# A change to a kernel

A Trainium2 kernel in Tile. Each change is traced through the code before it is run; then its result is given, and at the end why.

## The inputs

From the reference program:

~~~python
D_MODEL = 1024
BATCH = 1
SEQ = 1024
DEPTH = 1
DEC_BATCH = 1
DEC_SEQ = 32
PAST_LEN = 512
CHUNK = 64
HEAD_DIM = 64
N_HEADS_A = 8
BAND_CHUNKS_A = 8
REACH_A = BAND_CHUNKS_A * CHUNK
REL_CLIP_A = 128
N_HEADS_B = 8
N_KV_B = 2
GROUP_B = N_HEADS_B // N_KV_B
WINDOW_B = 128
BAND_CHUNKS_B = WINDOW_B // CHUNK
REACH_B = BAND_CHUNKS_B * CHUNK
N_BUCKETS = 32
T5_MAX_DIST = 128
WIDTH_A = N_HEADS_A * HEAD_DIM
WIDTH_B = N_HEADS_B * HEAD_DIM
KV_WIDTH_B = N_KV_B * HEAD_DIM
MIX_WIDTH = WIDTH_A + WIDTH_B
IN_WIDTH = 3 * WIDTH_A + WIDTH_B + 2 * KV_WIDTH_B
SPLITS = (WIDTH_A, 2 * WIDTH_A, 3 * WIDTH_A, 3 * WIDTH_A + WIDTH_B, 3 * WIDTH_A + WIDTH_B + KV_WIDTH_B)
D_FF = 2816
N_MOD = 9
FFN_RES = 0.5
EPS = 1e-6
SCALE = HEAD_DIM ** -0.5
NEG_INF = -1e30
kernel_name = "hybrid_streaming_encoder_step"
_drawn_inputs = setup_inputs
def setup_inputs(seed: int = 0) -> dict:
    key = jax.random.key(seed)
    ks = iter(jax.random.split(key, 32))
    def nrm(shape, s):
        return jax.random.normal(next(ks), shape, jnp.float32) * s
    la, lb = min(REACH_A, PAST_LEN), min(REACH_B, PAST_LEN)
    return {
        "x_prompt": nrm((BATCH, SEQ, D_MODEL), 1.0),
        "x_sample": nrm((DEC_BATCH, DEC_SEQ, D_MODEL), 1.0),
        "cache_a_k": nrm((DEPTH, DEC_BATCH, la, N_HEADS_A, HEAD_DIM), 1.0),
        "cache_a_v": nrm((DEPTH, DEC_BATCH, la, N_HEADS_A, HEAD_DIM), 1.0),
        "cache_b_k": nrm((DEPTH, DEC_BATCH, lb, N_KV_B, HEAD_DIM), 1.0),
        "cache_b_v": nrm((DEPTH, DEC_BATCH, lb, N_KV_B, HEAD_DIM), 1.0),
        "c_prompt": nrm((BATCH, D_MODEL), 1.0),
        "c_sample": nrm((DEC_BATCH, D_MODEL), 1.0),
        "w_mod": nrm((DEPTH, D_MODEL, N_MOD * D_MODEL), D_MODEL ** -0.5),
        "b_mod": nrm((DEPTH, N_MOD * D_MODEL), 0.02),
        "norm_gains": 1.0 + nrm((DEPTH, 6, D_MODEL), 0.05),
        "w1_gate": nrm((DEPTH, D_MODEL, D_FF), D_MODEL ** -0.5),
        "w1_up": nrm((DEPTH, D_MODEL, D_FF), D_MODEL ** -0.5),
        "w1_down": nrm((DEPTH, D_FF, D_MODEL), D_FF ** -0.5),
        "w_in": nrm((DEPTH, D_MODEL, IN_WIDTH), D_MODEL ** -0.5),
        "w_out": nrm((DEPTH, MIX_WIDTH, D_MODEL), MIX_WIDTH ** -0.5),
        "group_gains": 1.0 + nrm((DEPTH, MIX_WIDTH), 0.05),
        "rel_bias_a": nrm((DEPTH, N_HEADS_A, 2 * REL_CLIP_A + 1), 0.2),
        "t5_bias_table": nrm((N_HEADS_B, N_BUCKETS), 0.2),
        "sinks_b": nrm((DEPTH, N_HEADS_B), 1.0),
        "w2_gate": nrm((DEPTH, D_MODEL, D_FF), D_MODEL ** -0.5),
        "w2_up": nrm((DEPTH, D_MODEL, D_FF), D_MODEL ** -0.5),
        "w2_down": nrm((DEPTH, D_FF, D_MODEL), D_FF ** -0.5),
    }
def setup_inputs(seed=0):
    import zlib
    import numpy as np
    out = dict(_drawn_inputs(seed))
    spreads = {}
    factors = {'sinks_b': 8.0}
    for name, (base, spread) in spreads.items():
        noise = np.random.default_rng([zlib.crc32(name.encode()), seed]).standard_normal(out[name].shape)
        drawn = base * np.exp(spread * noise) if base else spread * noise
        out[name] = __import__('jax').numpy.asarray(drawn.astype(out[name].dtype))
    for name, factor in factors.items():
        out[name] = (out[name] * factor).astype(out[name].dtype)
    return out
~~~

## The kernel

This version passes the check below. Parts that the changes do not touch are left out, as marked.

~~~python
from contextlib import ExitStack
import concourse.bass as bass
import concourse.tile as tile
from concourse import mybir
from concourse._compat import with_exitstack
F32 = mybir.dt.float32
F32R = mybir.dt.float32r
I32 = mybir.dt.int32
AF = mybir.ActivationFunctionType
OP = mybir.AluOpType
AX = mybir.AxisListType
PSUM = bass.MemoryType.PSUM
DRAM = bass.MemoryType.DRAM
D = 1024
KT = D // 128
DFF = 2816
NF = DFF // 128
SEQ = 1024
# ... lines 19 to 22 left out
NEG = -1e30
TB = [(0, 384), (384, 384), (768, 288)]
SEGS = [[(0, 384, 0)], [(0, 384, 0)], [(0, 256, 0), (256, 288, 1)]]
T5_RANGES = [(-255, -91, 15), (-90, -64, 14), (-63, -46, 13), (-45, -32, 12), (-31, -23, 11),
             (-22, -16, 10), (-15, -12, 9), (-11, -8, 8), (-7, -7, 7), (-6, -6, 6), (-5, -5, 5),
# ... lines 28 to 34 stand in the diff
POOL_ADDS = (1, 2)
GN1 = 55
SC = (1, 3)
SCB = 1
JN = (1, 3)
# ... lines 40 to 45 left out
GNP = (0,)
PB = (1, 1, 1)
XFIRST = True
XAT = 99
INORDER = True
# ... lines 51 to 64 stand in the diff
KB = 0
SPLIT = "vav"
LEAD_B = 2
MANUAL = False
WAIT = 3
# ... lines 70 to 75 stand in the diff
@with_exitstack
def encoder_step(ctx: ExitStack, tc, x_prompt, x_sample, cache_a_k, cache_a_v, cache_b_k, cache_b_v,
                 c_prompt, c_sample, w_mod, b_mod, norm_gains, w1_gate, w1_up, w1_down, w_in, w_out,
                 group_gains, rel_bias_a, t5_bias_table, sinks_b, w2_gate, w2_up, w2_down,
                 y_prompt, y_sample, nak_p, nav_p, nbk_p, nbv_p, nak_s, nav_s, nbk_s, nbv_s):
    nc = tc.nc
    te, ve, ae, ge, dma = nc.tensor, nc.vector, nc.scalar, nc.gpsimd, nc.sync
    consts = ctx.enter_context(tc.tile_pool(name="consts", bufs=1))
    upool = ctx.enter_context(tc.tile_pool(name="upool", bufs=1))
    hpool = ctx.enter_context(tc.tile_pool(name="hpool", bufs=5))
    small = ctx.enter_context(tc.tile_pool(name="small", bufs=4))
    ps2 = ctx.enter_context(tc.tile_pool(name="ps2", bufs=2, space=PSUM))
# ... lines 88 to 90 left out
    phase, pools = ctx.enter_context(ExitStack()), {}
    def open_pools(name, **sizes):
        phase.close()
        pools.clear()
        for tag, bufs in sizes.items():
            pools[tag] = phase.enter_context(tc.tile_pool(name=name + tag, bufs=bufs, reuse_waits="tile"))
    def t_tile(tag, shape, name, dt=F32):
        return pools[tag].tile(shape, dt, name=name, tag=tag)
    def u_tile(tb, name, dt):
        if tb < 2:
            return upool.tile([128, KT, 384], dt, name=name, tag="u", bufs=6)
        return upool.tile([128, KT, 288], dt, name=name, tag="v", bufs=3)
    def g_tile(shape, name, dt=F32):
        return t_tile("g", shape, name, dt)
    def h_tile(shape, name, dt=F32):
        return hpool.tile(shape, dt, name=name, tag="h")
    def s_tile(shape, name, dt=F32):
        return t_tile("s", shape, name, dt)
    def p2(name, shape=(128, 2, 512)):
        return ps2.tile(list(shape), F32, name=name, tag="p2")
    def pc(name, shape=(128, 512)):
        return psc.tile(list(shape), F32, name=name, tag="pc")
    def p1(name, shape=(128, 512)):
        return ps1.tile(list(shape), F32, name=name, tag="p1")
# ... lines 115 to 117 left out
        in_order.enter_context(tc.manual_schedule(engines={mybir.EngineType.SP}))
    def load_x(tb):
        t0, w = TB[tb]
        n = w // 128
        if tb < 2:
            X = upool.tile([128, 3, D], F32, name="X", tag="u", bufs=6)
        else:
            X = upool.tile([128, 2, D], F32, name="X2", tag="v", bufs=3)
# ... lines 126 to 135 left out
    ge.iota(jp, pattern=[[1, 128]], base=0, channel_multiplier=-1)
    ident = consts.tile([128, 128], F32, name="ident")
    ve.tensor_scalar(ident, jp, 0.0, None, op0=OP.is_equal)
    ones = consts.tile([128, 1], F32, name="ones")
# ... lines 140 to 156 left out
    modT = consts.tile([128, 2, 72], F32, name="modT")
# ... lines 158 to 161 left out
    def mod_chunk(n):
        raws, k = [], 0
        for tag, nk in MODS[n]:
            r = t_tile(tag, [128, nk, 512], "wm")
# ... lines 166 to 171 left out
        pm = p1("pm")
        for kk in range(2):
# ... lines 174 to 179 left out
        pt = p1("pmt", (128, 4, 128))
# ... lines 181 to 183 left out
        ve.tensor_reduce(modT[:, :, cs], pt.rearrange("p b (g j) -> p j b g", g=4)[:, 0:2],
                         axis=AX.X, op=OP.add)
        coefs(4 * n, 4 * n + 4)
    def coefs(first, last):
        for seg in range(first // 8, (last + 7) // 8):
            lo, hi = max(first, 8 * seg), min(last, 8 * seg + 8)
            cs, ks, n = slice(lo, hi), slice(lo - 8 * seg, hi - 8 * seg), hi - lo
            ve.tensor_tensor(modT[:, :, cs], modT[:, :, cs],
                             cst[:, None, cs].to_broadcast([128, 2, n]), op=OP.add)
            sub, kind = divmod(seg, 3)
            if kind == 1:
                ve.scalar_tensor_tensor(acoef[:, sub, :, ks], modT[:, :, cs], 1.0,
                                        gain(2 * sub)[:, None, ks].to_broadcast([128, 2, n]),
                                        op0=OP.add, op1=OP.mult)
            elif kind == 2:
# ... lines 199 to 233 stand in the diff
        dma.dma_start(ta, rel_bias_a[0])
        ua = s_tile([8, 384], "ua")
        ve.memset(ua[:, 0:128], 0.0)
        ve.tensor_scalar(ua[:, 128:384], ta[:, 0:256], ta[:, 0:1], None, op0=OP.subtract)
        tt = s_tile([8, 32], "tt")
        dma.dma_start(tt, t5_bias_table)
        yield
        ubt = s_tile([8, 384], "ubt")
        for lo, hi, b in T5_RANGES:
            ve.tensor_copy(ubt[:, lo + 255:hi + 256], tt[:, b:b + 1].to_broadcast([8, hi - lo + 1]))
        ve.memset(ubt[:, 383:384], 0.0)
        rows = {}
        for kind, u in (("A", ua), ("B", ubt)):
            rows[kind] = dram.tile([8, 384], F32, name="rows_" + kind)
            dma.dma_start(rows[kind], u)
            ub[kind] = dram.tile([8, 128, 384], F32, name="skew_" + kind)
        yield
        for kind in "BA":
            for h in range(8):
                yield
                dma.dma_start(ub[kind][h], rows[kind][h:h + 1, :].to_broadcast([128, 384]))
                yield
        sk = consts.tile([128, 8], F32, name="sk")
        dma.dma_start(sk, bass.AP(tensor=sinks_b.tensor, offset=sinks_b.offset, ap=[[0, 128], [1, 8]]))
        sks = consts.tile([64, 4], F32, name="sks")
        for h in range(2):
            dma.dma_start(sks[32 * h:32 * h + 32], bass.AP(tensor=sinks_b.tensor, offset=sinks_b.offset + h,
                                                          ap=[[0, 32], [2, 4]]))
        nsk = consts.tile([128, 8], F32, name="nsk")
        ve.tensor_scalar(nsk, sk, -1.0, None, op0=OP.mult)
        ub["sk"], ub["sks"], ub["nsk"] = sk, sks, nsk
# ... lines 265 to 268 left out
        dma.dma_start(b, bass.AP(tensor=t.tensor, offset=off, ap=[[383, 128], [128 * 384, 2], [1, 256]]))
# ... lines 270 to 306 left out
        for _ in range(3):
# ... lines 308 to 313 left out
    def sumsq(src, kts, w, bank, ends, fold=True):
# ... lines 315 to 317 left out
        behind = []
        def add_up(sq, first, last):
            halves = (0,) if fold else (0, 1)
# ... lines 321 to 324 left out
        acc, first = None, True
        for c in range(n):
# ... lines 327 to 329 left out
            if fold:
# ... lines 331 to 335 left out
                acc = sq
            if behind:
                add_up(*behind.pop())
            if c in ends or not fold:
                behind.append((sq, first, c == n - 1))
                acc, first = None, False
# ... lines 342 to 357 left out
    def mean_rstd(src, kts, w, scale, ends, bank=None):
        bank = bank or pc
        pss = yield from sumsq(src, kts, w, bank, ends)
        y = rstd_cols(pss, w, scale)
        for _ in range(waits[0]):
            yield
        pr = bank("pr")
        for j, (c0, m) in enumerate(token_cols(w)):
            te.matmul(pr[:, c0:c0 + m], y[:m, j:j + 1].to_broadcast([m, 128]), ident[:m, :m], start=True, stop=True)
        yield
        return pr
    def norm_h(x, tb, j, H, ahead=0):
# ... lines 370 to 376 stand in the diff
        else:
            vs = [u_tile(tb, name, F32R) for name in ("h_hi", "h_lo")]
            hi, lo = [[v[:, k, :] for k in range(KT)] for v in vs]
            H[tb] = hi, lo, None
        def scaled(c, gated):
            n = h_tile([128, 2, 384], "n")
# ... lines 383 to 395 left out
        for c in range(KT // 2):
            n = ns[c] if ns else scaled(c, True)
            yield
            for q in range(2):
                k = 2 * c + q
                for a, b, st in SEGS[tb]:
                    sh = modT[:, st, 24 * j + k:24 * j + k + 1]
                    z = n[:, q, a:b]
                    if ns:
                        ac = acoef[:, j, st, k:k + 1]
                        ae.activation(hi[k][:, a:b], z, AF.Identity, bias=sh, scale=ac)
                        ve.tensor_scalar(z, z, ac, sh, op0=OP.mult, op1=OP.add)
# ... lines 408 to 414 stand in the diff
                            ge.tensor_tensor(lo[k][:, a:b], z, hi[k][:, a:b], op=OP.subtract)
            yield
    xs_dram = [[dram.tile([128, KT, TB[tb][1]], F32, name=f"xs{i}{tb}") for tb in range(3)] for i in range(3)]
    def resid(f, tb, j):
        w = TB[tb][1]
        r = yield from mean_rstd(f, range(KT), w, 1.0 / D, JR)
        for c in range(KT // 2):
            s = slice(2 * c, 2 * c + 2)
            x = h_tile([128, 2, 384], "xr")
            dma.dma_start(x[:, :, :w], xs_dram[j][tb][:, s, :])
# ... lines 425 to 435 left out
    def step(n):
        for _ in range(n):
            while side:
                turn[0] += 1
                i = turn[0] % min(ABREAST, len(side))
                try:
                    next(side[i])
                    break
                except StopIteration:
                    side.pop(i)
# ... lines 446 to 448 left out
    done = set()
    def begin(key, gen, first=False):
        side.insert(0 if first else len(side), marked(key, gen))
    def marked(key, gen):
        yield from gen
        done.add(key)
    def need(key):
        while key not in done:
            step(1)
    def between(f, tb, j, H):
# ... lines 459 to 468 stand in the diff
            self.r = []
            for d in range(2):
                r = t_tile("r", [128, 4, 256], "raw")
                dma.dma_start(r, wm[0, 512 * d:512 * d + 512, 256 * gi:256 * gi + 256]
                              .rearrange("(k p) n -> p k n", p=128))
                self.r.append(r)
            self.a = {f"A{f + 1}{d + 1}": self.r[d][:, :, 128 * f:128 * f + 128] for f in range(2) for d in range(2)}
            self.done, self.places = {}, []
        def of(self, name):
            a = self.a
            if name not in a:
                x, y, op = {"S1": ("A21", "A22", OP.add), "S2": ("S1", "A11", OP.subtract),
                            "S3": ("A11", "A21", OP.subtract), "S4": ("A12", "S2", OP.subtract)}[name]
                x, y = self.of(x), self.of(y)
# ... lines 483 to 575 stand in the diff
            stages += [(r, "g"), *held, (r, "u"), (r, "d")]
        def load(i):
            if i >= len(stages) or stages[i] in loaded:
                return
# ... lines 580 to 603 stand in the diff
                if (r, f, tb) not in sl:
                    sl[r, f, tb] = s_tile([128, 384], "sl")[:, :w]
                ae.activation(sl[r, f, tb], src, AF.Silu)
                return
            v = sl[r, f, tb]
# ... lines 609 to 646 stand in the diff
                if what == "g":
                    sl[r, f, tb] = v[name]
# ... lines 649 to 668 stand in the diff
                elif name == "S3":
                    plus(v["s"], "b", "s")
                    plus(temp("c", 1, 1), "d", "s")
                    made(r, what, 1, 1, v["c"])
# ... lines 673 to 685 stand in the diff
            if mp == 0:
                owns[tb] = tb not in begun
                begun.add(tb)
                if owns[tb]:
                    F[tb] = facc(tb)
                if r == final[tb]:
                    if key_out != "y" or tb == 1:
                        finish()
                    owns[tb, "own"] = marked((key_out, tb), after(tb))
            ps = p2("dn")
            for s in range(2):
                k = 2 * mp + s
                for q in range(2):
                    g, (h, l) = gs[r, q, tb], m.w[q, k // 4]
                    te.matmul(ps[:, s, :w], h[:, k % 4, :], g[:, 0, :w], start=q == 0, stop=False)
                    te.matmul(ps[:, s, :w], h[:, k % 4, :], g[:, 1, :w], start=False, stop=False)
                    te.matmul(ps[:, s, :w], l[:, k % 4, :], g[:, 0, :w], start=False, stop=q == 1)
            o = F[tb][:, 2 * mp:2 * mp + 2, :]
            if owns[tb]:
                ae.activation(o, ps[:, :, :w], AF.Copy)
            else:
# ... lines 707 to 713 stand in the diff
        yield
        load(1)
# ... lines 716 to 766 stand in the diff
    XT, H1 = [None] * 3, [None] * 3
    def transpose_x(tb, X, xs):
        xt = XT[tb] = u_tile(tb, "xt", F32)
        for i, (t, c0, n) in enumerate(token_tiles(tb)):
            src = xs if t == SEQ else X[:, i, :]
            pt = p2("pt", (128, KT, 128))
            for k in range(KT):
                te.transpose(pt[:, k, :n], src[:n, 128 * k:128 * k + 128], ident[:n, :n])
            for hf in range(2):
                (ae.copy if hf else ve.tensor_copy)(xt[:, 4 * hf:4 * hf + 4, c0:c0 + n], pt[:, 4 * hf:4 * hf + 4, :n])
            yield
    def start(tb):
        if tb not in XIN:
            XIN[tb] = load_x(tb)
        yield from transpose_x(tb, *XIN[tb])
        yield from norm_h(XT[tb], tb, 0, H1, 0 if tb else 4)
        if tb == 2:
            for t in range(3):
# ... lines 785 to 797 stand in the diff
            next(first)
        elif o == "n":
            for said in first:
                if said == "ahead":
                    break
        elif o == "w":
            next(ffn1)
        elif o == "y":
# ... lines 806 to 809 left out
    for tb in range(3):
        begin(("h1", tb), start(tb) if tb else first)
    for _ in ffn1:
        pass
    def v_proj(ws, vt, vs):
        def piece(t, c0, n):
            tb = next(b for b in range(3) if t < sum(TB[b]) or b == 2)
            ps = p1("pv")
            hi, lo, _ = H2[tb]
            for k in range(KT):
                wt, kk = ws[k // 4], k % 4
# ... lines 821 to 829 left out
    def qk_proj(w, dst, dst_s, scale):
        def piece(tb):
            t0, wd = TB[tb]
            hi, lo, _ = H2[tb]
            ps = p1("pq")
# ... lines 835 to 845 left out
        for _ in gen:
# ... lines 847 to 870 left out
    class TileA:
        def __init__(self, p, i):
            self.p, self.i = p, i
            self.k0 = max(0, i - 4)
            self.L = (i + 1 - self.k0) * 128
            self.P, self.PT = [None, None], [None, None]
# ... lines 877 to 883 left out
        def qk(self, h):
            p, i, k0, L = self.p, self.i, self.k0, self.L
            KQ = kqa[p][0]
# ... lines 887 to 925 left out
        def __init__(self, p, i):
            self.p, self.i = p, i
            self.k0 = max(0, i - 1)
            self.nt = i + 1 - self.k0
# ... lines 930 to 985 left out
        def __init__(self, kind, p):
            self.kind, self.p = kind, p
            self.Lc = PAST if kind == "A" else WIN_B
# ... lines 989 to 1057 left out
        piece = start_qb(p, w)
        for tb in range(3):
# ... lines 1060 to 1074 left out
        piece = start_va(g, ws)
        for tb in range(3):
# ... lines 1077 to 1084 left out
    def flow_ka(p, w):
        KQ = t_tile("w", [128, 2, 1024], "KQ", F32)
        KQs = pools["m"].tile([128, 2, DEC], F32, name="KQs", bufs=3)
        kqa[p] = (KQ, KQs)
        piece = qk_proj(w, KQ[:, 0, :], KQs[:, 0, :], 1.0)
        for tb in range(3):
# ... lines 1091 to 1093 left out
        piece = qk_proj(w, KQ[:, 1, :], KQs[:, 1, :], 0.125)
        for tb in range(3):
# ... lines 1096 to 1115 left out
            prep[kind, p] = {"bias": bias, "bias_s": bias_tiles(kind, p, bias)}
# ... lines 1117 to 1121 left out
        bias = aux[:, 0].rearrange("p (h a) b -> p h (a b)", h=2)
        kc = t_tile("r", [128, 512], "kc", F32)
        prep[kind, p] = {"bias": bias, "bias_s": bias_tiles(kind, p, bias), "kc": kc, "cv": cv}
# ... lines 1125 to 1174 left out
    for tb in range(3):
# ... lines 1176 to 1197 left out
    tiles, opens = [], {}
# ... lines 1199 to 1201 left out
        tiles += [(TileB if kind == "B" else TileA)(p, i) for i in range(8)]
    for _, p, i in sorted((i + LAG * (p - 2) + (0 if i < 0 else 0), p, i) for p in (2, 3) for i in range(-1, 8)):
        if i < 0:
            opens[len(tiles)] = [("A", p)]
        tiles.append(TileA(p, i) if i >= 0 else TileS("A", p))
    whole = [max(n for n, t in enumerate(tiles) if isinstance(t, TileA) and t.i // 3 == tb) for tb in range(3)]
    ready = set()
    def flow(units):
        loaded = [primed.pop() if primed else units[0][1]()]
        for i, (key, load, run_) in enumerate(units):
# ... lines 1212 to 1250 left out
        tb, m = outs.pop(0)
# ... lines 1252 to 1259 left out
        ps = p1("wo")
# ... lines 1261 to 1280 left out
        for key in opens.get(n, []):
            while key not in ready:
                budget -= next(now, 0)
        while preps and n in opens:
# ... lines 1285 to 1294 left out
    todo = []
    for t in range(N):
        at = max(-1, t - lead(t))
# ... lines 1298 to 1307 left out
    with tc.manual_schedule(engines={mybir.EngineType.PE}) if MANUAL else ExitStack():
# ... lines 1309 to 1349 left out
    F3 = [None] * 3
    XP = {}
    def tokens_first(tb):
        xp = upool.tile([128, 3, KT, 128], F32, name="xp", tag="u", bufs=6)
        for i, (t, c0, n) in enumerate(token_tiles(tb)):
            xt = XP[tb, i] = xp[:, i]
            xr = t_tile("r", [128, KT, 128], "raw", F32)
            dma.dma_start(xr[:, :, :n], xs_dram[2][tb][:, :, c0:c0 + n])
            yield
            for hf in range(2):
                pt = p1("px", (128, 4, 128))
                for k in range(4):
                    te.transpose(pt[:n, k, :], xr[:, 4 * hf + k, :n], ident)
                ae.activation(xt[:n, 4 * hf:4 * hf + 4], pt[:n], AF.Copy)
                yield
    def finale(tb):
# ... lines 1366 to 1375 left out
        for i, (t, c0, n) in enumerate(token_tiles(tb)):
            xt = XP[tb, i]
            for k0 in (0, 4):
                pt = p1("py", (128, 4, 128))
                for k in range(4):
                    te.transpose(pt[:n, k, :], f[:, k0 + k, c0:c0 + n], ident)
                o = xt[:n, k0:k0 + 4]
                ve.scalar_tensor_tensor(o, pt[:n], y[:n, i:i + 1], o, op0=OP.mult, op1=OP.add)
                yield
# ... lines 1385 to 1400 stand in the diff
        "w_mod", "b_mod", "norm_gains", "w1_gate", "w1_up", "w1_down", "w_in", "w_out", "group_gains",
        "rel_bias_a", "t5_bias_table", "sinks_b", "w2_gate", "w2_up", "w2_down"]
_OUTS = [(1, 1024, 1024), (1, 32, 1024), (1, 1, 512, 8, 64), (1, 1, 512, 8, 64), (1, 1, 128, 2, 64),
         (1, 1, 128, 2, 64), (1, 1, 32, 8, 64), (1, 1, 32, 8, 64), (1, 1, 32, 2, 64), (1, 1, 32, 2, 64)]
def kernel(**inputs):
# ... lines 1406 to 1408 left out
    from concourse.bass_utils import run_bass_kernel_spmd as _run
    nc = _bacc.Bacc("TRN2", target_bir_lowering=False, num_devices=1, dynamic_dma_scratch_size=1024)
    arrays, args = {}, []
    for name in _INS:
        a = _np.ascontiguousarray(inputs[name])
        arrays[f"in_{name}_dram"] = a
        args.append(nc.dram_tensor(f"in_{name}_dram", a.shape, mybir.dt.from_np(a.dtype), kind="ExternalInput").ap())
    for i, shape in enumerate(_OUTS):
        args.append(nc.dram_tensor(f"out_{i}_dram", shape, F32, kind="ExternalOutput").ap())
# ... lines 1418 to 1421 left out
~~~

## The check

Each version is built for the chip and then run in the instruction-level simulator with its race detector on. The run must end, and the outputs must be finite and agree with the reference within bounds. A version can fail by a data race, a semaphore race, a deadlock, NaN or inf, wrong values, a read of memory that it has not written, or a refusal by the build. The simulator fills memory that was never written with NaN and refuses most reads of bytes that still belong to an earlier tile. Tile gives a tile its slot at its first write; tiles of one tag take their slots in the order in which the code first writes them, while other ready work may be reordered; a deadlock over slots is found when the kernel is built. The race detector takes semaphore waits and drains, with what follows from them, as order. Queue order serves between TensorE's matmuls and transposes, except in the row-tile case below; on another engine it does not order a compute instruction's write after an earlier compute instruction's read, whatever the distance. It also counts as data races, when nothing orders them, two engines on one PSUM bank and 32-partition quadrant, reads included; two matmuls from different row tiles of one tiling mode into one bank and quadrant; and two Pool instructions in which different Q7 cores both read or both write the same 16 partitions, the cores being counted from each operand's start partition. A wait on an engine's compute instruction covers its earlier compute instructions. Most reads of SBUF or PSUM bytes last written under another tensor's name are refused, padding included.

## Change 1, to the kernel above

~~~diff
--- before.py
+++ after.py
@@ -28,7 +28,7 @@
              (-4, -4, 4), (-3, -3, 3), (-2, -2, 2), (-1, -1, 1), (0, 0, 0), (1, 1, 17), (2, 2, 18),
              (3, 3, 19), (4, 4, 20), (5, 5, 21), (6, 6, 22), (7, 7, 23), (8, 11, 24), (12, 15, 25),
              (16, 22, 26), (23, 31, 27), (32, 45, 28), (46, 63, 29), (64, 90, 30), (91, 127, 31)]
-PACE = 1
+PACE = 2
 FAST = 10
 OUTSTEP = 6
 ABREAST = 1
@@ -51,14 +51,11 @@
 START = "x02nw1y3"
 LEAD = 2
 LAST = 3
-PLAIN = 7
-STEPS = {"h1": (5, 5), "h3": (6, 6)}
+PLAIN = 6
 FFN1 = {"ux": 3, "r": 4, "w": 4, "g": 6, "s": 11}
-FFN2 = {"ux": 3, "r": 4, "w": 4, "g": 6, "s": 11}
+FFN2 = {"ux": 3, "g": 6, "s": 11, "r": 4, "w": 4}
 MIX = {"w": 8, "r": 3, "g": 5, "s": 5, "m": 1}
 MODS = [(("ux", 6), ("r", 2))] * 4
-ZPOOL = (1, 0, 1, 0)
-LATE = 1
 PRIME = 0
 PFILL = 5
 KEARLY = 1
@@ -70,6 +67,7 @@
 PREP = 3
 STAGES = ((0, 34), (37, 54))
 RATE = 1.0
+INLINE = {mybir.EngineType.DVE, mybir.EngineType.Activation, mybir.EngineType.PE}
 OUTS = (0,) * 13 + (1,) * 5
 LAG = 0.5
 KEEP = [(5, 6, 7), None, None]
@@ -199,35 +197,56 @@
                 ve.scalar_tensor_tensor(gcoef[:, sub, :, ks], modT[:, :, cs], 1.0 if sub == 1 else 0.5,
                                         gain(2 * sub + 1)[:, None, ks].to_broadcast([128, 2, n]),
                                         op0=OP.mult, op1=OP.mult)
-    def mod_aside(c0, nc_):
-        w = 128 * nc_
-        acc = [s_tile([128, 384], "macc")[:, :w] for _ in range(2)]
-        for g in range(4):
-            r = h_tile([128, 2, 384], "wma")[:, :, :w]
-            dma.dma_start(r, w_mod[0, 256 * g:256 * (g + 1), 128 * c0:128 * c0 + w]
-                          .rearrange("(k p) n -> p k n", p=128))
+    def mod_all(first, last):
+        pieces = [(c0, g) for c0 in range(first, last, 3) for g in range(4)]
+        tiles = {}
+        def fetch(i):
+            if i < len(pieces):
+                c0, g = pieces[i]
+                w = 128 * min(3, last - c0)
+                r = tiles[i] = h_tile([128, 2, 384], "wma")[:, :, :w]
+                dma.dma_start(r, w_mod[0, 256 * g:256 * (g + 1), 128 * c0:128 * c0 + w]
+                              .rearrange("(k p) n -> p k n", p=128))
+        fetch(0)
+        for i, (c0, g) in enumerate(pieces):
+            n = min(3, last - c0)
+            if g == 0:
+                acc = [s_tile([128, 384], "macc")[:, :128 * n] for _ in range(2)]
+            fetch(i + 1)
+            r = tiles.pop(i)
             for kk in range(2):
                 k = 2 * g + kk
                 for j in range(2):
                     c = csil[:, k, j:j + 1]
                     if k == 0:
-                        ve.tensor_scalar(acc[j], r[:, kk], c, None, op0=OP.mult)
+                        ae.activation(acc[j], r[:, kk], AF.Copy, scale=c)
                     else:
                         ve.scalar_tensor_tensor(acc[j], r[:, kk], c, acc[j], op0=OP.mult, op1=OP.add)
                 yield
-        yield
-        yield
-        pm = pc("pms")[:, :2 * nc_].rearrange("p (j b) -> p j b", j=2)
-        for j in range(2):
-            for b in range(nc_):
-                te.matmul(pm[:, j, b:b + 1], acc[j][:, 128 * b:128 * b + 128], ones, start=j == 0 and b == 0,
-                          stop=j == 1 and b == nc_ - 1, skip_group_check=True)
-        ve.tensor_copy(modT[:, :, c0:c0 + nc_], pm)
-        coefs(c0, c0 + nc_)
-        yield
-    def mod_all(first, last):
-        for c0 in range(first, last, 3):
-            yield from mod_aside(c0, min(3, last - c0))
+            if g == 3:
+                yield
+                yield
+                pt = pc("pmt", (128, 4, 128))[:, :n]
+                for j in range(2):
+                    if j:
+                        pt = pc("pmt", (128, 4, 128))[:, :n]
+                    for b in range(n):
+                        te.transpose(pt[:, b, :], acc[j][:, 128 * b:128 * b + 128], ident)
+                    yield
+                    ve.tensor_reduce(modT[:, j, c0:c0 + n], pt, axis=AX.X, op=OP.add)
+                coefs(c0, c0 + n)
+                yield
+    def mod_and_bias():
+        bias = bias_rows()
+        for _ in range(3):
+            next(bias)
+            yield
+        for n, _ in enumerate(mod_all(16, 64)):
+            if n % 4 == 3:
+                next(bias, None)
+            yield
+        for _ in bias:
+            yield
     ub = {}
     def bias_rows():
         ta = s_tile([8, 257], "ta")
@@ -370,7 +389,7 @@
         w = TB[tb][1]
         r = yield from mean_rstd(x, range(KT), w, 1.0 / D, JN)
         if tb < 2:
-            halves = [pools["ux"].tile([128, 2, 4, 384], F32R, name="h", tag="ux") if j == 0 and tb == 0 and q == 0 else
+            halves = [pools["ux"].tile([128, 2, 4, 384], F32R, name="h", tag="ux") if (j, tb, q) == (0, 0, 0) else
                       upool.tile([128, 2, 4, 384], F32R, name="h", tag="u", bufs=6) for q in range(2)]
             hi, lo = [[halves[k // 4][:, e, k % 4, :] for k in range(KT)] for e in range(2)]
             H[tb] = hi, lo, halves
@@ -408,7 +427,7 @@
                         (ge if q else ve).tensor_tensor(lo[k][:, a:b], z, hi[k][:, a:b], op=OP.subtract)
                     else:
                         ae.activation(hi[k][:, a:b], z, AF.Identity, bias=sh)
-                        if k % 4 < 3:
+                        if k % 4 < 3 or j == 2:
                             ve.scalar_tensor_tensor(lo[k][:, a:b], z, sh, hi[k][:, a:b], op0=OP.add, op1=OP.subtract)
                         else:
                             ae.activation(z, z, AF.Identity, bias=sh)
@@ -459,10 +478,14 @@
         yield from resid(f, tb, j)
         dma.dma_start(xs_dram[j + 1][tb], f)
         yield from norm_h(f, tb, j + 1, H)
-    def pair_of(src, tag="w", at=None):
-        w = at if at is not None else t_tile(tag, [128, 2, 4, 128], "w", F32R)
+    deferred = []
+    def flush():
+        while deferred:
+            deferred.pop(0)()
+    def pair_of(src, at=None):
+        w = at if at is not None else t_tile("w", [128, 2, 4, 128], "w", F32R)
         ae.activation(w[:, 0], src, AF.Copy)
-        ve.tensor_tensor(w[:, 1], src, w[:, 0], op=OP.subtract)
+        deferred.append(lambda: ve.tensor_tensor(w[:, 1], src, w[:, 0], op=OP.subtract))
         return w[:, 0], w[:, 1]
     class Mat:
         def __init__(self, wm, gi):
@@ -483,93 +506,103 @@
                 a[name] = h_tile([128, 4, 128], "ws")
                 ve.tensor_tensor(a[name], x, y, op=op)
             return a[name]
+        def begin(self, name):
+            if name not in self.done:
+                self.done[name] = pair_of(self.of(name), self.places.pop(0) if self.places else None)
         def split(self, name):
-            if name not in self.done:
-                self.done[name] = pair_of(self.of(name), *(self.places.pop(0) if self.places else ()))
+            self.begin(name)
+            flush()
             return self.done[name]
     class Rows:
-        def __init__(self, wm, gi, tag):
-            self.raw, self.w, self.tag = [], {}, tag
+        def __init__(self, wm, gi, whole):
+            self.raw, self.w, self.whole = [], {}, {}
             for ff in (2 * gi, 2 * gi + 1):
                 r = t_tile("r", [128, KT, 128], "raw")
                 dma.dma_start(r, wm[0, 128 * ff:128 * ff + 128, :].rearrange("p (k n) -> p k n", n=128))
                 self.raw.append(r)
-        def split(self, q, hf):
-            if (q, hf) in self.w:
-                return
-            if self.tag == "w":
-                self.w[q, hf] = pair_of(self.raw[q][:, 4 * hf:4 * hf + 4])
-                return
-            t = t_tile(self.tag, [128, 2, KT, 128], "wd", F32R)
-            ae.activation(t[:, 0], self.raw[q], AF.Copy)
-            ve.tensor_tensor(t[:, 1], self.raw[q], t[:, 0], op=OP.subtract)
-            for h in range(2):
-                self.w[q, h] = t[:, 0, 4 * h:4 * h + 4], t[:, 1, 4 * h:4 * h + 4]
+            if whole:
+                self.whole = {q: t_tile("ux", [128, 2, 2, 4, 128], "wd", F32R) for q in range(2)}
+        def begin(self, q, hf):
+            if (q, hf) not in self.w:
+                at = self.whole[q][:, hf] if self.whole else None
+                self.w[q, hf] = pair_of(self.raw[q][:, 4 * hf:4 * hf + 4], at)
     def product(ps, w, x, first, last):
         n = len(x[0])
         for k in range(n):
             for q, (a, b) in enumerate(((0, 0), (0, 1), (1, 0))):
                 te.matmul(ps, w[a][:, k, :], x[b][k], start=first and k == 0 and q == 0,
                           stop=last and k == n - 1 and q == 2, skip_group_check=True)
-    def combos(H, out, tags):
+    def combos(H, out, tags, parts):
         def u(tag, name):
             if tag == "ux":
                 return pools["ux"].tile([128, 2, 4, 384], F32R, name=name, tag="ux")
             return upool.tile([128, 2, 4, 384], F32R, name=name, tag="u", bufs=6)
-        t = {}
+        t = out.setdefault("tiles", {})
         tags = dict(tags)
         def cut(name, s, v):
             o = t[name]
             ae.activation(o[:, 0, s, :], v, AF.Copy)
-            ve.tensor_tensor(o[:, 1, s, :], v, o[:, 0, s, :], op=OP.subtract)
-        def whole(x, s, e):
+            deferred.append(lambda: ve.tensor_tensor(o[:, 1, s, :], v, o[:, 0, s, :], op=OP.subtract))
+        def whole(x, s):
             z = h_tile([128, 2, 384], "z")
-            e.tensor_tensor(z, x[:, 0, s, :].bitcast(F32), x[:, 1, s, :].bitcast(F32), op=OP.add)
+            ve.tensor_tensor(z, x[:, 0, s, :].bitcast(F32), x[:, 1, s, :].bitcast(F32), op=OP.add)
             return z
-        for name in ("T3", "T1", "T2"):
-            t[name] = u(tags[name], name.lower())
+        def give(name):
+            out[name] = [[t[name][:, e, k, :] for k in range(4)] for e in range(2)]
         steps = (slice(0, 2), slice(2, 4))
-        for s in steps:
-            z11 = whole(H[1][2][1], s, ge)
-            z10 = whole(H[1][2][0], s, ve)
-            z00 = whole(H[0][2][0], s, ge)
-            yield
-            ve.tensor_tensor(z11, z11, z10, op=OP.subtract)
-            yield
-            cut("T3", s, z11)
-            ve.tensor_tensor(z10, z10, z00, op=OP.subtract)
-            yield
-            cut("T1", s, z10)
-            ve.tensor_tensor(z00, z00, z11, op=OP.add)
-            yield
-            cut("T2", s, z00)
-            yield
-        t["T4"] = u(tags["T4"], "t4")
-        for s in steps:
-            z01 = whole(H[0][2][1], s, ve)
-            z2 = whole(t["T2"], s, ge)
-            yield
-            ve.tensor_tensor(z01, z01, z2, op=OP.subtract)
-            yield
-            cut("T4", s, z01)
-            yield
-        for name in t:
-            out[name] = [[t[name][:, e, k, :] for k in range(4)] for e in range(2)]
+        if 0 in parts:
+            for name in ("T3", "T1", "T2"):
+                t[name] = u(tags[name], name.lower())
+            for s in steps:
+                z11 = whole(H[1][2][1], s)
+                z10 = whole(H[1][2][0], s)
+                z00 = whole(H[0][2][0], s)
+                yield
+                ve.tensor_tensor(z11, z11, z10, op=OP.subtract)
+                yield
+                cut("T3", s, z11)
+                ve.tensor_tensor(z10, z10, z00, op=OP.subtract)
+                yield
+                cut("T1", s, z10)
+                ve.tensor_tensor(z00, z00, z11, op=OP.add)
+                yield
+                cut("T2", s, z00)
+                yield
+            for name in ("T3", "T1", "T2"):
+                give(name)
+        if 1 in parts:
+            t["T4"] = u(tags["T4"], "t4")
+            for s in steps:
+                z01 = whole(H[0][2][1], s)
+                z2 = whole(t["T2"], s)
+                yield
+                ve.tensor_tensor(z01, z01, z2, op=OP.subtract)
+                cut("T4", s, z01)
+                yield
+            give("T4")
     def rounds(key):
         both, n = (0, 1, 2), NF // 2
         if key == "h3":
             return [(g, (tb,)) for tb in both for g in range(LEAD)] + [(g, both) for g in range(LEAD, n)]
         return [(g, (0, 1)) for g in range(LAST)] + [(g, both) for g in range(LAST, n)] + \
             [(g, (2,)) for g in range(LAST)]
+    def paces(key, r, what, blocks, n):
+        if key == "h3" and len(blocks) == 1:
+            return 6
+        if r == 0 or len(blocks) == 1:
+            return 5
+        if key == "h1" and r < PLAIN:
+            return (3 if len(blocks) == 2 else 2) if what == "g" else 1
+        return int(what == "g" and n not in (1, 4) or r == PLAIN)
     STRASSEN = [("A11", "B11", "a", 2), ("A12", "B21", "a", 2), ("S2", "T2", "b", 0), ("S1", "T1", "d", 0),
                 ("S3", "T3", "b", 0), ("A22", "T4", "e", 2), ("A21", None, None, 2), ("S4", "B22", "d", 0)]
-    def ffn(key, H, tags, F, facc, wg, wu, wd, per_group, key_out, after, beside=lambda: None):
+    def ffn(key, H, tags, F, facc, wg, wu, wd, key_out, after, behind):
         plan = rounds(key)
         begun = set()
         final = {tb: max(i for i, (g, t) in enumerate(plan) if tb in t) for tb in range(3)}
         T, sl, gs, loaded = {}, {}, {}, {}
-        pace = 2
         fast = {r for r, (g, t) in enumerate(plan) if len(t) == 3 and (key == "h3" or g >= PLAIN)}
+        fixed = (min(fast), len(plan) - 1) if key == "h3" else (LAST, NF // 2)
         stages = []
         for r, (gi, blocks) in enumerate(plan):
             held = [stages.pop()] if r else []
@@ -580,24 +613,18 @@
             r, what = stages[i]
             gi, blocks = plan[r]
             if what == "d":
-                loaded[r, what] = Rows(wd, gi, "ux" if key == "h1" and len(blocks) == 1 else "w")
+                loaded[r, what] = Rows(wd, gi, key == "h1" and len(blocks) == 1)
             else:
                 loaded[r, what] = Mat((wg, wu)[what == "u"], gi)
-        def ready(i):
+        def ready(i, piece):
             if i >= len(stages):
                 return
             load(i)
-            r, what = stages[i]
-            m = loaded[r, what]
-            if what == "d":
-                m.split(0, 0)
-                m.split(1, 0)
-            elif r in fast:
-                m.of("S4")
-                m.split("A11")
+            m = loaded[stages[i]]
+            if stages[i][1] == "d":
+                m.begin(piece, 0)
             else:
-                m.split("A11")
-                m.split("A12")
+                m.begin(("A11", "A12")[piece])
         def made(r, what, f, tb, src):
             w = TB[tb][1]
             if what == "g":
@@ -609,38 +636,48 @@
             g = gs[r, f, tb] = g_tile([128, 2, 384], "gg", F32R)
             ve.tensor_tensor(v, v, src, op=OP.mult)
             ae.activation(g[:, 0, :w], v, AF.Copy)
-            ve.tensor_tensor(g[:, 1, :w], v, g[:, 0, :w], op=OP.subtract)
+            deferred.append(lambda: ve.tensor_tensor(g[:, 1, :w], v, g[:, 0, :w], op=OP.subtract))
         def half(tb, d):
             return [e[4 * d:4 * d + 4] for e in H[tb][:2]]
-        def plain(r, what, m, tbs, beside):
-            n = 0
-            for f in range(2):
-                w_ = [m.split(f"A{f + 1}{d + 1}") for d in range(2)]
-                for tb in tbs:
-                    w = TB[tb][1]
-                    ps = p1("gate" if what == "g" else "up")
+        def plain(r, what, m, tbs, early):
+            for d in range(2):
+                m.begin(f"A1{d + 1}")
+            todo, last = [(f, tb) for f in range(2) for tb in tbs], None
+            flush()
+            for n, (f, tb) in enumerate(todo):
+                if f and tb == tbs[0]:
                     for d in range(2):
-                        product(ps[:, :w], w_[d], half(tb, d), d == 0, d == 1)
-                        if f == 0:
-                            m.split(f"A2{d + 1}")
-                    made(r, what, f, tb, ps[:, :w])
-                    beside(n)
-                    n += 1
-                    step(STEPS[key][len(tbs) > 1 or r == 0])
-        def strassen(r, what, m, two, beside):
+                        m.begin(f"A2{d + 1}")
+                    flush()
+                w = TB[tb][1]
+                ps = p1("gate" if what == "g" else "up")
+                for d in range(2):
+                    product(ps[:, :w], m.done[f"A{f + 1}{d + 1}"], half(tb, d), d == 0, d == 1)
+                    if len(tbs) == 1 and f == 0:
+                        m.begin(f"A2{d + 1}")
+                    elif len(tbs) == 1:
+                        early(d)
+                if len(tbs) > 1:
+                    k = n - f * len(tbs)
+                    if k < 2:
+                        early(k) if f else m.begin(f"A2{k + 1}")
+                if last:
+                    made(r, what, *last)
+                flush()
+                last = f, tb, ps[:, :w]
+                step(paces(key, r, what, tbs, n))
+            made(r, what, *last)
+        def strassen(r, what, m, early):
             w, w2 = 384, TB[2][1]
-            B = {"B11": half(0, 0), "B21": half(0, 1), "B22": half(1, 1), **T}
+            B = {"B11": half(0, 0), "B21": half(0, 1), "B22": half(1, 1)}
             banks, v = {}, {}
             def bank(name):
                 if name not in banks:
-                    if name in "bd":
-                        t = p2("gu")
-                        banks["b"], banks["d"] = t[:, 0, :w], t[:, 1, :w]
-                    elif name in "01":
+                    if name in "01":
                         t = p2("g2")
                         banks["0"], banks["1"] = t[:, 0, :w2], t[:, 1, :w2]
                     else:
-                        banks[name] = p1("ge")[:, :w]
+                        banks[name] = (pc if name == "e" else p1)("g" + name)[:, :w]
                 return banks[name]
             def temp(name, f, tb):
                 v[name] = s_tile([128, 384], "sl" if what == "g" else "ut")
@@ -649,20 +686,8 @@
                 return v[name]
             def plus(out, b, x):
                 ve.tensor_tensor(out, banks[b], v[x], op=OP.add)
-            seq = [x for x in STRASSEN if two or x[1]]
-            for n, (name, x, at, blk2) in enumerate(seq):
-                w_ = m.split(name)
-                for nx in seq[n + 1:n + 3]:
-                    m.split(nx[0])
-                if x:
-                    product(bank(at), w_, B[x], name in ("A11", "S2", "S1", "A22"), True)
-                if two and blk2:
-                    f, d = int(name[1]) - 1, int(name[2]) - 1
-                    product(bank(str(f)), w_, half(2, d), name in ("A11", "A22"), True)
-                beside(n)
-                if name == "A11":
-                    ae.activation(temp("s", 1, 0), banks["a"], AF.Copy)
-                elif name == "A12":
+            def after_product(name):
+                if name == "A12":
                     made(r, what, 0, 0, banks["a"])
                 elif name == "S2":
                     plus(temp("u", 0, 1), "b", "s")
@@ -673,13 +698,36 @@
                 elif name == "A22":
                     plus(v["s"], "e", "s")
                     made(r, what, 1, 0, v["s"])
+                elif name == "A21":
+                    made(r, what, 0, 2, banks["0"])
+                    made(r, what, 1, 2, banks["1"])
                 elif name == "S4":
                     plus(v["u"], "d", "u")
                     made(r, what, 0, 1, v["u"])
-                elif name == "A21":
-                    made(r, what, 0, 2, banks["0"])
-                    made(r, what, 1, 2, banks["1"])
-                step(pace)
+            names = [x[0] for x in STRASSEN]
+            for n, (name, x, at, blk2) in enumerate(STRASSEN):
+                w_ = m.done[name]
+                if x == "T4" and x not in T:
+                    need((key, x))
+                    flush()
+                if x:
+                    product(bank(at), w_, B.get(x) or T[x], name in ("A11", "S2", "S1", "A22"), True)
+                if blk2:
+                    f, d = int(name[1]) - 1, int(name[2]) - 1
+                    product(bank(str(f)), w_, half(2, d), name in ("A11", "A22"), True)
+                if n == 0:
+                    ae.activation(temp("s", 1, 0), banks["a"], AF.Copy)
+                if n < 6:
+                    m.begin(names[n + 2])
+                else:
+                    early(n - 6)
+                if n:
+                    after_product(names[n - 1])
+                flush()
+                if n < 5:
+                    m.of(names[n + 3])
+                step(paces(key, r, what, (0, 1, 2), n))
+            after_product(names[-1])
         owns = {}
         def down(r, tb, m, mp):
             w = TB[tb][1]
@@ -707,7 +755,7 @@
                 ve.tensor_tensor(o, ps[:, :, :w], o, op=OP.add)
             if r == final[tb]:
                 next(owns[tb, "own"])
-            step(1)
+            step(1 if key == "h3" or r not in fast or mp % 2 == 0 or tb == 2 else 0)
             if r == final[tb] and mp == KT // 2 - 1:
                 side.append(owns[tb, "own"])
         load(0)
@@ -716,51 +764,62 @@
         yield
         if key == "h3":
             begin((key, 2), between(F2[2], 2, 1, H3))
+        steady = ExitStack()
         for i, (r, what) in enumerate(stages):
             gi, blocks = plan[r]
-            if (key, r, what) == ("h1", 0, "u"):
+            if key == "h1" and (r, what) == (0, "u"):
                 continue
+            if what != "d":
+                for tb in blocks if r else ():
+                    need((key, tb))
+            if (r, what) == (min(fast), "g"):
+                need((key, "T"))
+                flush()
+                if key == "h1":
+                    begin((key, "T4"), combos(H, T, tags, (1,)), first=True)
+            if (r, what) == (fixed[0], "g"):
+                steady.enter_context(tc.manual_schedule(engines=INLINE))
+            if (r, what) == (fixed[1], "u" if key == "h3" else "g"):
+                flush()
+                steady.close()
             load(i)
             m = loaded[r, what]
-            def nexts(n, last, i=i):
-                if n == 0:
-                    load(i + 1)
-                elif n == last:
-                    ready(i + 1)
             if what == "d":
+                load(i + 1)
+                ending = any(r == final[tb] for tb in blocks)
+                todo = [(tb, mp) for tb in blocks for mp in range(4)] if ending else \
+                    [(tb, mp) for h in range(2) for tb in blocks for mp in (2 * h, 2 * h + 1)]
                 for q in range(2):
-                    m.split(q, 0)
-                order = list(blocks)
-                ending = any(r == final[tb] for tb in order)
-                todo = [(tb, mp) for tb in order for mp in range(4)] if ending else \
-                    [(tb, mp) for h in range(2) for tb in order for mp in (2 * h, 2 * h + 1)]
+                    m.begin(q, 0)
                 for n, (tb, mp) in enumerate(todo):
-                    if n == 1:
-                        for q in range(2):
-                            m.split(q, 1)
+                    flush()
+                    if n < 2:
+                        m.begin(n, 1)
+                    if n >= len(todo) - 2:
+                        ready(i + 1, n - len(todo) + 2)
                     down(r, tb, m, mp)
-                    nexts(n, len(todo) - 3)
-            elif r == 0 and key == "h1":
+            elif key == "h1" and r == 0:
                 mu = loaded[r, "u"]
-                mu.places = [(None, p) for p in wide()] + [("r",)]
+                mu.places = wide() + [t_tile("r", [128, 2, 4, 128], "w", F32R)]
                 for tb in blocks:
                     need((key, tb))
                     last = tb == blocks[-1]
-                    plain(r, "g", m, [tb], lambda n: None)
-                    plain(r, "u", mu, [tb], lambda n, last=last: nexts(n, 1, i + 1) if last else None)
+                    plain(r, "g", m, [tb], lambda k: None)
+                    plain(r, "u", mu, [tb], lambda k, last=last: last and ready(i + 2, k))
             elif r in fast:
-                need((key, "T"))
-                strassen(r, what, m, 2 in blocks, lambda n: nexts(n, 4 if what == "g" else 5))
+                load(i + 1)
+                for name in ("A11", "A12"):
+                    m.begin(name)
+                strassen(r, what, m, lambda k: ready(i + 1, k))
             else:
-                for tb in blocks:
-                    need((key, tb))
-                if what == "g" and (key, r) in (("h1", PLAIN - 1), ("h3", 2 * LEAD)):
-                    begin((key, "T"), combos(H, T, tags), first=key == "h1")
-                plain(r, what, m, blocks, lambda n: nexts(n, 2 * len(blocks) - 1))
-            if what == "u" or (key, r) == ("h1", 0):
-                per_group(r)
-                if gi == NF // 2 - 1:
-                    beside()
+                load(i + 1)
+                flush()
+                if what == "g" and r == (PLAIN - 1 if key == "h1" else 2 * LEAD):
+                    begin((key, "T"), combos(H, T, tags, (0,) if key == "h1" else (0, 1)), first=key == "h1")
+                plain(r, what, m, blocks, lambda k: ready(i + 1, k))
+            if what == "u" or key == "h1" and (r, what) == (0, "g"):
+                behind(r, gi)
+        flush()
     def wide():
         t = upool.tile([128, 3, 2, 4, 128], F32R, name="wu", tag="u", bufs=6)
         return [t[:, i] for i in range(3)]
@@ -785,13 +844,12 @@
                 dma.dma_start(xs_dram[0][t], XT[t])
     F1 = [None] * 3
     H2, H3 = [None] * 3, [None] * 3
-    def mod_rest(r):
+    def mod_rest(r, gi):
         if r == 0:
             in_order.close()
-            begin("mod", mod_all(16, 64))
-            begin("bias", bias_rows())
-    ffn1 = ffn("h1", H1, (("T3", "ux"), ("T1", "u"), ("T2", "ux"), ("T4", "u")), F1, lambda tb: u_tile(tb, "facc", F32), w1_gate, w1_up, w1_down, mod_rest, "h2",
-               lambda tb: between(F1[tb], tb, 0, H2))
+            begin("mod", mod_and_bias())
+    ffn1 = ffn("h1", H1, (("T3", "ux"), ("T1", "u"), ("T2", "ux"), ("T4", "u")), F1, lambda tb: u_tile(tb, "facc", F32),
+               w1_gate, w1_up, w1_down, "h2", lambda tb: between(F1[tb], tb, 0, H2), mod_rest)
     first = start(0)
     for o in START:
         if o == "x":
@@ -1385,16 +1443,17 @@
             dst = y_sample[0] if t == SEQ else y_prompt[0, t:t + 128]
             dma.dma_start(dst.rearrange("t (k c) -> t k c", c=128), xt[:n])
             yield
-    def beside():
-        for t in (1, 0, 2):
-            begin(("xp", t), tokens_first(t))
+    def behind(r, gi):
+        if r == 3 * LEAD:
+            begin("mod", mod_all(64, 72))
+        if gi == NF // 2 - 1:
+            for t in (1, 0, 2):
+                begin(("xp", t), tokens_first(t))
     open_pools("f2", **FFN2)
     def facc2(tb):
         return u_tile(tb, "facc", F32) if tb else pools["ux"].tile([128, KT, 384], F32, name="facc", tag="ux")
-    def beside_lead(r):
-        if r == 3 * LEAD:
-            begin("mod", mod_all(64, 72))
-    for _ in ffn("h3", H3, (("T3", "ux"), ("T1", "x"), ("T2", "ux"), ("T4", "x")), F3, facc2, w2_gate, w2_up, w2_down, beside_lead, "y", finale, beside):
+    for _ in ffn("h3", H3, (("T3", "ux"), ("T1", "u"), ("T2", "ux"), ("T4", "u")), F3, facc2, w2_gate, w2_up, w2_down,
+                 "y", finale, behind):
         pass
     finish()
 _INS = ["x_prompt", "x_sample", "cache_a_k", "cache_a_v", "cache_b_k", "cache_b_v", "c_prompt", "c_sample",
~~~

### Trace

**Step 1, hunks in order.**
- Constants: `PACE` 2, `PLAIN` 6, `FFN2` reordered, `INLINE` = DVE, Activation, PE.
- `mod_all`: one `wma` h tile fetched ahead, ScalarE first product, transposes into a `pc` bank, reduce into `modT`. `mod_and_bias` joins it with the bias rows.
- `norm_h`: `or j == 2` selects a DVE form.
- `deferred`/`flush`: low halves are emitted later. `pair_of`, `Mat`, `Rows` (tag `ux` when whole).
- `combos`: split into parts 0 and 1; whole sums all on DVE.
- `paces`, `ready`, `made`, `plain`, `strassen`: new order; bank `e` in `pc`, `b` and `d` in `p1`.
- `ffn` loop: manual scheduling between two stages. Tail: `behind`.

**Step 2, mod arithmetic.** `te.transpose(pt[:, b, :], acc[j][:, 128 * b:...], ident)` gives pt[c,b,p] = acc[p,128b+c]; `tensor_reduce(modT[:, j, c0:c0 + n], pt, axis=AX.X)` sums p. pt is [128,n,128], n=3, or 2 for 70..71: 512n bytes, within one 2 KiB bank. The bank is read before the j=1 bank is requested, so one `pc` tile is held. Pieces for (16,64): 64; `fetch(i + 1)` at i=63 does nothing. acc is first written at k=0 by ScalarE, reading `c` as a [128,1] scale; the Trainium skill's ScalarE page allows a per-partition pointer scale. `coefs(c0, c0+n)` follows both reductions.

**Step 3, is a low half read before its deferred write?** In `plain`, A11 and A12 are begun, then `flush()`, then the products. For f=1 the first trip begins A21/A22 and flushes. In `strassen` there is no flush before n=0. After a strassen stage, `early(0)` and `early(1)` run at n=6,7, each followed by `flush()`. After a "d" stage, `ready(i + 1, 0)` at n=len-2 is flushed at n=len-1; A12 stays pending until the flush at n=0 and is read at n=1. The first fast stage flushes explicitly. For "d", `flush()` precedes every `down`; (q,1) is begun at n=0,1 and first read at mp 2, n≥2. The last `made` of a "u" stage leaves g's low half pending, and the same flush covers it. Closures bind function locals, so no late rebinding.

**Step 4, `w` slots (4) in order.** Strassen: A11 0, A12 1, S2 2, S1 3; S3 begun at n=2 takes 0 (A11 read at n=0), A22 takes 1, A21 at n=4 takes 2 (S2 read at n=2), S4 takes 3 (S1 read at n=3), next A11 at n=6 takes 0 (S3 read at n=4), next A12 takes 1. In "d", the next A11 is begun when only mp 2,3 remain, which use hf=1. No inversion under in-order PE, ACT, DVE.

**Step 5, PSUM.** p1: `a` is live with `b` at n=2; `made` of A12 then reads `a`, and `d` at n=3 finds it free. S3 adds to `b`, S4 to `d`, after their partial reads (PE order and semaphores). `b` is released at n=5 and `d` at the end. `e` plus one mod bank makes two `pc` tiles. The count of `psc` is in a left-out line. `start` falls only on the first matmul of each bank half; `0` and `1` lie in separate 2 KiB banks.

**Step 6, combos in h3.** Fifteen calls: call 5 cuts T2's first half, 10 its second; call 11 reads the first, 13 the second. Pace is 6 at (4,g), block (2,). Calls 1–6, flush, calls 7–12, then (3,d) with `flush()` before its first `down` and `step(1)` as call 13. With combos alone in `side`, both reads follow a flush. `need((key, 2))` has already drained the only generator visibly queued.

**Step 7, u and ux slots in h1.** ux: H1[0] first half, T3, T2: three. u: H[0] second half, H[1] two, facc two, T1: six of six. T4 would be the seventh; its first write is in (6,g), after the last plain reading of H[1] half 0 at (5,u) and after z10, and strassen reads only half(1,1). That slot is released. In h3 facc of block 0 is in ux and half(1,0) was last read at (3,u) and by z10. Whole `wd` tiles start only after the strassen rounds, when ux frees.

**Step 8, h slots (5) under manual DVE order.** At (5,g), pace 2: calls 5,6 leave z00's low cut pending while three new z tiles are written: 4 tiles, plus the paused mod's `wma`. With one `wma` this is 5; with two (paused between kk=0 and kk=1) it would be 6, and the sixth waits for a DVE read later in order, a deadlock. Steps from (1,g) to (5,g): 12+8+4+12+8+4+12+8+6+12+12+6 = 104. If mod is alone then, 3 go to bias and 101 = 7·13+10: past the four pieces, one `wma`. At (6,g), 20 further calls (2+12+6) give 121 = 9·13+4: even, one `wma`; S1, S2, z01, z2 and it make 5. At n=1 S1 is flushed before S3 is written: again 5. Any calls still owed to `start(2)` shift this, and an odd number below eight would break one place. The yields of `sumsq` are left out, so this stays open, with the printed count fitting.

**Step 9, T4 timing.** Round 6 has pace 1: calls at n=0..3 and completion at n=4, the last cut flushed at n=4; the product at n=5 reads T4. `need((key, x))` is there otherwise.

**Step 10, s and g slots.** At the start of a "u" stage: six sl, two macc, one temp: 9 of 11; u and c follow releases of sl, so at most 11. gg: six for round r, read in d(r) before u(r+1).

**Step 11, the missing `need` at h3 round 0.** `for tb in blocks if r else ()` drops need((h3,0)). Who completes H3[0] is in left-out lines of the attention phase; no printed line shows it unfinished.

**Step 12, weighing.** No certain fault follows. The riskiest access is T2's low half read by `whole(t["T2"], s)`, closed by `flush()` ahead of `down`; the largest remaining risk is the h-slot deadlock of step 8, then step 11. The forecast is a pass, with deadlock as the main alternative.

Verdict before the run: it passes the check (chance of passing: 66 in 100).

### Result

The version passed the check.

## Why change 1 passed

A near version deadlocked:

~~~text
DeadlockException: Deadlock detected!
Tile t4_3238 (needed by I-3266, InstActivation from kernel.py::541) is waiting for a slot of tag 'u' of pool 'upool' (bufs=6); all of that tag's slots are held by facc_1057, facc_1099, h_252, h_481, h_482, t1_3062.
Tile raw_3467 (needed by I-3468, InstDMACopy from kernel.py::492) is waiting for a slot of tag 'r' of pool 'f1r' (bufs=4); all of that tag's slots are held by raw_3030, raw_3246, raw_3248, raw_3465.
Tile dn_3305 (needed by I-3306, InstMatmult from kernel.py::738) is waiting for a slot of tag 'p2' of pool 'ps2' (bufs=2); all of that tag's slots are held by dn_3271, dn_3290.
[cut]
~~~

From that version to this one (the hunks that bear on the fault; 2 others are left out):

~~~diff
--- before.py
+++ after.py
@@ -530,10 +533,10 @@
                 te.matmul(ps, w[a][:, k, :], x[b][k], start=first and k == 0 and q == 0,
                           stop=last and k == n - 1 and q == 2, skip_group_check=True)
-    def combos(H, out, tags):
+    def combos(H, out, tags, parts):
         def u(tag, name):
             if tag == "ux":
                 return pools["ux"].tile([128, 2, 4, 384], F32R, name=name, tag="ux")
             return upool.tile([128, 2, 4, 384], F32R, name=name, tag="u", bufs=6)
-        t = {}
+        t = out.setdefault("tiles", {})
         tags = dict(tags)
         def cut(name, s, v):
@@ -545,33 +548,37 @@
             ve.tensor_tensor(z, x[:, 0, s, :].bitcast(F32), x[:, 1, s, :].bitcast(F32), op=OP.add)
             return z
-        for name in ("T3", "T1", "T2"):
-            t[name] = u(tags[name], name.lower())
+        def give(name):
+            out[name] = [[t[name][:, e, k, :] for k in range(4)] for e in range(2)]
         steps = (slice(0, 2), slice(2, 4))
-        for s in steps:
-            z11 = whole(H[1][2][1], s)
-            z10 = whole(H[1][2][0], s)
-            z00 = whole(H[0][2][0], s)
-            yield
-            ve.tensor_tensor(z11, z11, z10, op=OP.subtract)
-            yield
-            cut("T3", s, z11)
-            ve.tensor_tensor(z10, z10, z00, op=OP.subtract)
-            yield
-            cut("T1", s, z10)
-            ve.tensor_tensor(z00, z00, z11, op=OP.add)
-            yield
-            cut("T2", s, z00)
-            yield
-        t["T4"] = u(tags["T4"], "t4")
-        for s in steps:
-            z01 = whole(H[0][2][1], s)
-            z2 = whole(t["T2"], s)
-            yield
-            ve.tensor_tensor(z01, z01, z2, op=OP.subtract)
-            yield
-            cut("T4", s, z01)
-            yield
-        for name in t:
-            out[name] = [[t[name][:, e, k, :] for k in range(4)] for e in range(2)]
+        if 0 in parts:
+            for name in ("T3", "T1", "T2"):
+                t[name] = u(tags[name], name.lower())
+            for s in steps:
+                z11 = whole(H[1][2][1], s)
+                z10 = whole(H[1][2][0], s)
+                z00 = whole(H[0][2][0], s)
+                yield
+                ve.tensor_tensor(z11, z11, z10, op=OP.subtract)
+                yield
+                cut("T3", s, z11)
+                ve.tensor_tensor(z10, z10, z00, op=OP.subtract)
+                yield
+                cut("T1", s, z10)
+                ve.tensor_tensor(z00, z00, z11, op=OP.add)
+                yield
+                cut("T2", s, z00)
+                yield
+            for name in ("T3", "T1", "T2"):
+                give(name)
+        if 1 in parts:
+            t["T4"] = u(tags["T4"], "t4")
+            for s in steps:
+                z01 = whole(H[0][2][1], s)
+                z2 = whole(t["T2"], s)
+                yield
+                ve.tensor_tensor(z01, z01, z2, op=OP.subtract)
+                cut("T4", s, z01)
+                yield
+            give("T4")
     def rounds(key):
         both, n = (0, 1, 2), NF // 2
@@ -581,11 +588,11 @@
             [(g, (2,)) for g in range(LAST)]
     def paces(key, r, what, blocks, n):
-        if key == "h3":
-            return 6 if len(blocks) == 1 else 2
+        if key == "h3" and len(blocks) == 1:
+            return 6
         if r == 0 or len(blocks) == 1:
             return 5
-        if r < PLAIN:
+        if key == "h1" and r < PLAIN:
             return (3 if len(blocks) == 2 else 2) if what == "g" else 1
-        return int(what == "g" and n not in (1, 4))
+        return int(what == "g" and n not in (1, 4) or r == PLAIN)
     STRASSEN = [("A11", "B11", "a", 2), ("A12", "B21", "a", 2), ("S2", "T2", "b", 0), ("S1", "T1", "d", 0),
                 ("S3", "T3", "b", 0), ("A22", "T4", "e", 2), ("A21", None, None, 2), ("S4", "B22", "d", 0)]
@@ -701,6 +708,9 @@
             for n, (name, x, at, blk2) in enumerate(STRASSEN):
                 w_ = m.done[name]
+                if x == "T4" and x not in T:
+                    need((key, x))
+                    flush()
                 if x:
-                    product(bank(at), w_, B[x], name in ("A11", "S2", "S1", "A22"), True)
+                    product(bank(at), w_, B.get(x) or T[x], name in ("A11", "S2", "S1", "A22"), True)
                 if blk2:
                     f, d = int(name[1]) - 1, int(name[2]) - 1
@@ -765,4 +775,7 @@
             if (r, what) == (min(fast), "g"):
                 need((key, "T"))
+                flush()
+                if key == "h1":
+                    begin((key, "T4"), combos(H, T, tags, (1,)), first=True)
             if (r, what) == (fixed[0], "g"):
                 steady.enter_context(tc.manual_schedule(engines=INLINE))
@@ -803,5 +816,5 @@
                 flush()
                 if what == "g" and r == (PLAIN - 1 if key == "h1" else 2 * LEAD):
-                    begin((key, "T"), combos(H, T, tags), first=key == "h1")
+                    begin((key, "T"), combos(H, T, tags, (0,) if key == "h1" else (0, 1)), first=key == "h1")
                 plain(r, what, m, blocks, lambda k: ready(i + 1, k))
             if what == "u" or key == "h1" and (r, what) == (0, "g"):
~~~

The tightest place is tag `u` in h1. When `T1` has been written, its six slots hold H1[0]'s second half, both halves of H1[1], two `facc` tiles and `T1`. These are exactly the six names in the message. T4 is a seventh tile, so it can only take the slot of H1[1]'s first half. The plain products of block 1 read that half until (5,u).

In the near version one `combos` ran T4 straight after T2. It began at (5,g), whose six trips of pace 2 give 12 calls. The thirteenth call, in the steps of (4,d), writes T4 through `cut`, before (5,u) in stage order. `INLINE` keeps DVE, ScalarE and PE in written order. The low-half subtract that `cut` defers reads the result of the T4 activation, so on DVE it likely blocks the later `ve.tensor_tensor(o, ps[:, :, :w], o, op=OP.add)` that evacuates the `dn` banks. PE then never reaches (5,u), which would free the half. The waits on T4 and on `dn_3305` fit this; the `raw` wait likely follows from it.

Here `(0,) if key == "h1"` stops the first part at T2, and `combos(H, T, tags, (1,))` begins only at (6,g), after (5,u). `need((key, x))` and `flush()` guard its product. The deciding rule is a slot taken at first write, as the check's text says, and kept until the last access of its tile, here a read.

The trace in hindsight. The forecast was right. Step 7 decided it: six `u` tiles counted by name, T4 as "the seventh", first written in (6,g) after (5,u). The near version's message lists the same six. Recounts agree: 104 steps, 13 calls per mod group, 121 = 9·13+4, fifteen `combos` calls in h3, ten for part 0. Step 12 ranked T2's low half and the h slots above the T4 slot, which was the place the near version broke. The pass settles, for this build, the h-slot doubt of step 8, the `psc` count of step 5 and the dropped `need` of step 11. Those three rested on left-out lines. No chip run is shown.

To carry over. When a generator that writes a new tile is paced beside in-order engine streams, find the stage where its first write falls and check that the last reader of the slot it needs is written earlier.
